# A change to a kernel

A Trainium2 kernel in Tile. Each change is traced through the code before it is run; then its result is given, and at the end why.

## The inputs

From the reference program:

~~~python
D_MODEL = 2048
BATCH = 1
SEQ = 512
DEPTH = 1
N_META = 16
CHUNK = 128
PAD = CHUNK - N_META
A_HEADS = 8
A_DK = 64
A_DV = 2 * A_DK
Q_W = A_HEADS * 2 * A_DK
V_W = A_HEADS * A_DV
D_SSM = D_MODEL
S_HEADDIM = 64
S_HEADS = D_SSM // S_HEADDIM
S_GROUPS = 4
S_HPG = S_HEADS // S_GROUPS
S_STATE = 128
S_CONV = 4
CONV_DIM = D_SSM + 2 * S_GROUPS * S_STATE
SPLIT_SIZES = [Q_W, Q_W, V_W, V_W, D_SSM, CONV_DIM, S_HEADS, D_MODEL, D_MODEL]
P_IN = sum(SPLIT_SIZES)
SPLIT_IDX = [int(v) for v in np.cumsum(SPLIT_SIZES)[:-1]]
EPS = 1e-6
NEG = -1e30
kernel_name = 'hybrid_diffattn_ssd_gated_merge'
_first_inputs = setup_inputs
_narrow_inputs = setup_inputs
~~~

The reference program's inputs, by name, type and shape:

~~~text
x: float32 [1, 512, 2048]
meta: float32 [16, 2048]
norm_g: float32 [1, 2048]
w_in: float32 [1, 2048, 13344]
conv_w: float32 [1, 4, 3072]
conv_b: float32 [1, 3072]
dt_bias: float32 [1, 32]
a_log: float32 [1, 32]
d_skip: float32 [1, 32]
ssm_norm_g: float32 [1, 2048]
lam_q1: float32 [1, 64]
lam_k1: float32 [1, 64]
lam_q2: float32 [1, 64]
lam_k2: float32 [1, 64]
subln_g: float32 [1, 128]
w_br_attn: float32 [1, 1024, 2048]
w_br_ssm: float32 [1, 2048, 2048]
w_out: float32 [1, 2048, 2048]
final_g: float32 [2048]
~~~

## The kernel

This version passes the check below. Parts that the changes do not touch are left out, as marked.

~~~python
from contextlib import ExitStack
import numpy as np
import concourse.bass as bass
import concourse.tile as tile
from concourse import mybir
from concourse._compat import with_exitstack
from concourse.masks import make_identity
F32 = mybir.dt.float32
F32R = mybir.dt.float32r
AF = mybir.ActivationFunctionType
ALU = mybir.AluOpType
PSUM = bass.MemoryType.PSUM
DRAM = bass.MemoryType.DRAM
P = 128
D = 2048
S = 512
M = 16
L = S + M
HL = L // 2
KT = D // P
NT = S // P
OUT = (KT, P, S)
EPS = 1e-6
NH = 8
NG = 4
HPG = 8
LAM_INIT = 0.2
FAR = 1e33
MA_FIRST = 4
C_Q, C_K, C_V, C_G, C_Z, C_X = 0, 1024, 2048, 3072, 4096, 6144
C_B, C_C, C_DT, C_MA, C_MS = 8192, 8704, 9216, 9248, 11296
ORDER = ("P1", "P5", "P6", "P7", "P4", "P2", "P3")
K_IN = (list(range(8)), list(range(8, 16)))
K_ATT = ([0, 2, 4, 6], [1, 3, 5, 7])
K_OUT = (list(range(0, KT, 2)), list(range(1, KT, 2)))
K_SSM = ([4 * g + j for g in range(NG) for j in range(2)], [4 * g + 2 + j for g in range(NG) for j in range(2)])
def plan():
    def gate(name, i):
        return (name, i, "S", "in", [({"ma": C_MA, "ms": C_MS, "z": C_Z}[name] + 256 * i, 256)])
    jobs = [("ma", 0, "F", "in", [(C_MA, 256)]), ("dt", 0, "F", "dt", [(0, P)])]
    for h in range(NH):
        jobs.append(("qk", h, "S", "in", [(C_Q + P * h, P), (C_K + P * h, P)]))
        jobs.append(("vg", h, "S", "in", [(C_V + P * h, P), (C_G + P * h, P)]))
    jobs += [gate("ma", i) for i in range(1, MA_FIRST)]
    for g in range(NG):
        jobs.append(("bc", g, "S", "in", [(C_B + P * g, P), (C_C + P * g, P)]))
    for j in range(8):
        jobs.append(("xs", j, "S", "in", [(C_X + 256 * j, 256)]))
    rest = [("ma", i) for i in range(MA_FIRST, 8)] + [("ms", i) for i in range(8)]
    for g in range(NG):
        jobs += [gate("z", 2 * g), gate("z", 2 * g + 1)]
        for _ in range((2, 2, 2, 6)[g]):
            jobs.append(gate(*rest.pop(0)))
    for i in range(8):
        jobs.append(("ya", i, "F", "att", [(256 * i, 256)]))
    for i in range(8):
        jobs.append(("ys", i, "S", "ssm", [(256 * i, 256)]))
    for i in range(8):
        jobs.append(("out", i, "S", "out", [(256 * i, 256)]))
    return jobs
def halves(mat):
    return {"in": K_IN, "att": K_ATT, "ssm": K_SSM, "out": K_OUT}[mat]
def pack_weights(mats):
    out = []
    for _, _, form, mat, cols in plan():
        w = mats[mat]
        w = np.concatenate([w[:, c:c + n] for c, n in cols], axis=1)
        w = w.reshape(-1, P, w.shape[1])
        if form == "S":
            k0, k1 = halves(mat)
            blocks = [w[k0, :, :P], w[k0, :, P:], w[k1, :, P:], w[k1, :, :P]]
            w = np.concatenate([b.transpose(1, 0, 2).reshape(P, -1) for b in blocks], axis=1)
            out.append(w.reshape(P, -1, 1024).transpose(1, 0, 2))
        else:
            kt = 1024 // w.shape[2]
            out.append(w.reshape(-1, kt, P, w.shape[2]).transpose(0, 2, 1, 3).reshape(-1, P, 1024))
    return np.ascontiguousarray(np.concatenate(out, axis=0))
@with_exitstack
def block_kernel(ctx, tc, t_in, out):
    nc = tc.nc
    act, dve, pool, pe, sp = nc.scalar, nc.vector, nc.gpsimd, nc.tensor, nc.sync
    wd = t_in["w_all"]
    jobs = plan()
    const = ctx.enter_context(tc.tile_pool(name="const", bufs=1))
    wp = ctx.enter_context(tc.tile_pool(name="wp", bufs=1))
    xb = ctx.enter_context(tc.tile_pool(name="xb", bufs=1))
    dram = ctx.enter_context(tc.tile_pool(name="dram", bufs=1, space=DRAM))
    pss = ctx.enter_context(tc.tile_pool(name="pss", bufs=1, space=PSUM))
    def side_ps():
        return pss.tile([P, 512], F32, tag="s", bufs=4, name="s_ps")
    def dense_ps():
        return psd.tile([P, 512], F32, tag="d", bufs=ps_bufs, name="d_ps")
    d_ths = dram.tile([KT, P, S], F32, name="d_ths")
    d_tha = dram.tile([KT, P, S], F32, name="d_tha")
    d_t1 = dram.tile([KT, P, S], F32, name="d_t1")
    d_yg = dram.tile([2, 2, P, 8, 256], F32, name="d_yg")
    d_oa = dram.tile([2, 2, P, 4, 256], F32, name="d_oa")
    d_acs = dram.tile([32, S], F32, name="d_acs")
    d_dt = dram.tile([32, L], F32, name="d_dt")
    d_x = dram.tile([24, P, L], F32, name="d_x")
    d_sz = dram.tile([KT, P, S], F32, name="d_sz")
    tiles_of = []
    n_tiles = 0
    for _, _, form, mat, _ in jobs:
        n = 2 if mat in ("att", "dt") else 4
        tiles_of.append(list(range(n_tiles, n_tiles + n)))
        n_tiles += n
    WB = 5
    wt = {}
    wstate = {"next": 0, "done": 0}
    def pump(most=1 << 30):
        while wstate["next"] < min(wstate["done"] + WB, n_tiles, most):
            i = wstate["next"]
            w = wp.tile([P, 1024], F32, tag="w", bufs=WB, name="w")
            sp.dma_start(w, wd[i])
            wt[i] = w
            wstate["next"] += 1
    def release(n=1):
        wstate["done"] += n
        pump()
    def split(src, n=512):
        h = wp.tile([P, 512], F32R, tag="wh", bufs=5, name="wh")
        l = wp.tile([P, 512], F32R, tag="wl", bufs=5, name="wl")
        act.activation(h[:, :n], src, AF.Copy)
        dve.tensor_tensor(l[:, :n], src, h[:, :n].bitcast(F32), ALU.subtract)
        return h, l
    def padd(dst, a, b):
        pool.tensor_tensor(dst, a, b, ALU.add)
    def psub(dst, a, b):
        pool.tensor_tensor(dst, a, b, ALU.subtract)
    def vsub(dst, a, b):
        dve.tensor_tensor(dst, a, b, ALU.subtract)
    def vadd(dst, a, b):
        dve.tensor_tensor(dst, a, b, ALU.add)
    def pmul(dst, a, b):
        pool.tensor_tensor(dst, a, b, ALU.mult)
    tasks, active = [], []
    pace = {"space": 4, "since": 1 << 30, "max": 3, "steps": 1}
    def run_side():
        pace["since"] += 1
        if tasks and len(active) < pace["max"] and pace["since"] >= pace["space"]:
            active.append(tasks.pop(0))
            pace["since"] = 0
        for g in list(active):
            if next(g, 0) is not None:
                active.remove(g)
    def drain():
        while tasks or active:
            run_side()
    xv = {}
    TOK = {"P1": "B11", "P5": "T1", "P6": "T2", "P7": "T3", "P4": "T4", "P2": "B21", "P3": "B22"}
    def strassen(ji, width, lo, dst, fin, add=None):
        mat = jobs[ji][3]
        kp = 4 if mat == "att" else 8
        nu = kp // 4
        st = {}
        add = add or padd
        def block(b, u):
            at = {"A11": 0, "A21": 1, "A22": 2, "A12": 3}[b] * nu + u
            return wt[tiles_of[ji][at // 2]][:, (at % 2) * 512:(at % 2 + 1) * 512]
        def sums(p, u):
            us = slice(u * 512, (u + 1) * 512)
            pump()
            if p == "P5":
                if u == 0:
                    st["S"] = wp.tile([P, 1024], F32, tag="S", bufs=1, name="S")
                padd(st["S"][:, us], block("A21", u), block("A22", u))
            elif p == "P6":
                psub(st["S"][:, us], st["S"][:, us], block("A11", u))
            elif p == "P7":
                psub(block("A21", u), block("A11", u), block("A21", u))
            elif p == "P3":
                psub(block("A12", u), block("A12", u), st["S"][:, us])
        def prep(p, u):
            pump()
            if p in ("P5", "P6"):
                return split(st["S"][:, u * 512:(u + 1) * 512])
            r = split(block({"P1": "A11", "P7": "A21", "P4": "A22", "P2": "A12", "P3": "A12"}[p], u))
            if u == nu - 1:
                release({"P7": 2, "P4": 1, "P3": 1}.get(p, 0))
            return r
        def ctile(tag):
            st[tag] = wp.tile([P, HL], F32, tag=tag, bufs=1, name=tag)
            return st[tag][:, :width]
        def quadrant(f, n, eng, a, b):
            d = dst(f, n)
            skip = width - d.shape[-1]
            eng(d, a[:, skip:width], b[:, skip:width])
            later(lambda: fin(f, n, d))
        def post(p, ps):
            a = ps[:, :width]
            if p == "P1":
                act.activation(ctile("c1"), a, AF.Copy)
            elif p == "P5":
                act.activation(ctile("c5"), a, AF.Copy)
            elif p == "P6":
                vadd(ctile("u2"), a, st["c1"][:, :width])
                add(ctile("u4"), st["u2"][:, :width], st["c5"][:, :width])
            elif p == "P7":
                vadd(ctile("u3"), a, st["u2"][:, :width])
                quadrant(1, 1, add, st["u3"], st["c5"])
            elif p == "P4":
                quadrant(1, 0, vadd, a, st["u3"])
            elif p == "P2":
                quadrant(0, 0, vadd, a, st["c1"])
            else:
                quadrant(0, 1, vadd, a, st["u4"])
        def mm(p, u, h, l):
            if u == 0:
                st["ps"] = dense_ps()
            ps = st["ps"]
            xh, xl = xv[TOK[p]]
            for k in range(4):
                kk = 4 * u + k
                ks = slice(k * P, (k + 1) * P)
                for i, (a, x) in enumerate(((h, xh), (h, xl), (l, xh))):
                    pe.matmul(ps[:, :width], lhsT=a[:, ks], rhs=x[:, kk, lo:lo + width],
                              start=(kk == 0 and i == 0), stop=(kk == kp - 1 and i == 2))
            if u == nu - 1:
                later(lambda: post(p, ps))
        for p in ORDER:
            for u in range(nu):
                yield (lambda p=p, u=u: sums(p, u)), (lambda p=p, u=u: prep(p, u)), (lambda hl, p=p, u=u: mm(p, u, *hl))
    def plain(ji, evac, lo=0, width=256, banks=None):
        mat = jobs[ji][3]
        nc_ = len(tiles_of[ji])
        st = {}
        def prep(c, u):
            pump()
            r = split(wt[tiles_of[ji][c]][:, u * 512:(u + 1) * 512])
            if u == 1:
                release(1)
            return r
        def tok(kk):
            if mat == "att":
                return ("B11", "B12") if kk % 2 == 0 else ("B21", "B22"), kk // 2
            return ("B11", "B12") if kk < 8 else ("B21", "B22"), kk % 8
        def mm(c, u, h, l):
            first, last = c == 0 and u == 0, c == nc_ - 1 and u == 1
            nf = 1 if mat == "dt" else 2
            kt = 4 // nf
            if first:
                st["b"] = banks() if banks else [dense_ps() for _ in range(2 * nf)]
            for f in range(nf):
                for n in range(2):
                    b = st["b"][2 * f + n]
                    for k in range(kt):
                        q, ki = tok(2 * kt * c + kt * u + k)
                        xh, xl = xv[q[n]]
                        cs = slice(k * nf * P + f * P, k * nf * P + (f + 1) * P)
                        for i, (a, x) in enumerate(((h, xh), (h, xl), (l, xh))):
                            pe.matmul(b[:, :width], lhsT=a[:, cs], rhs=x[:, ki, lo:lo + width],
                                      start=(first and k == 0 and i == 0), stop=(last and k == kt - 1 and i == 2))
                    if last:
                        evac(f, n, b[:, :width])
        for c in range(nc_):
            for u in range(2):
                yield None, (lambda c=c, u=u: prep(c, u)), (lambda hl, c=c, u=u: mm(c, u, *hl))
    SUMS, LOOK = 2, 3
    summed, waiting, posts = [], [], []
    def later(fn, units=1):
        posts.append([units, fn])
    def run_posts():
        due, rest = [], []
        for e in posts:
            e[0] -= 1
            (rest if e[0] >= 0 else due).append(e)
        posts[:] = rest
        for _, fn in due:
            fn()
    def run_unit():
        hl, mm, beside, after = waiting.pop(0)
        mm(hl)
        run_posts()
        if after is not None:
            later(after, 6)
        if beside:
            for _ in range(pace["steps"]):
                run_side()
    def prepare():
        prep, *rest = summed.pop(0)
        waiting.append((prep(), *rest))
        if len(waiting) > LOOK:
            run_unit()
    def dense(units, beside=True, after=None, before=None):
        units = list(units)
        for i, (sums, prep, mm) in enumerate(units):
            if len(summed) >= SUMS:
                prepare()
            if before and i in before:
                before[i]()
            if sums:
                sums()
            summed.append((prep, mm, beside, after if i == len(units) - 1 else None))
    def flush_units():
        while summed:
            prepare()
        while waiting:
            run_unit()
    def flush():
        flush_units()
        while posts:
            run_posts()
    job_at = {(j[0], j[1]): ji for ji, j in enumerate(jobs)}
    def cload(name, shape, pl=None):
        t = (pl or const).tile(shape, F32, name=f"c_{name}")
        sp.dma_start(t, t_in[name])
        return t
    def xslot(pl, tag, shape):
        n = shape[0] * shape[1]
        t = pl.tile([P, 8 * (256 if pl is yp else HL)], F32R, tag=tag, bufs={"x": 8, "y": 6}[tag], name=tag)
        return t[:, :n].rearrange("p (k n) -> p k n", k=shape[0])
    def xsplit(dst, src, ks):
        h, l = dst
        act.activation(h[:, ks], src, AF.Copy)
        dve.tensor_tensor(l[:, ks], src, h[:, ks].bitcast(F32), ALU.subtract)
    gn = cload("norm_g", [P, KT])
    actx = ExitStack()
    yp = None
    ps_bufs = 3
    psd = actx.enter_context(tc.tile_pool(name="psd", bufs=1, space=PSUM))
    pso = actx.enter_context(tc.tile_pool(name="pso", bufs=1, space=PSUM))
    xt = actx.enter_context(tc.tile_pool(name="xt", bufs=1))
    gq = actx.enter_context(tc.tile_pool(name="gq", bufs=2))
    stx = ExitStack()
    st0 = stx.enter_context(tc.tile_pool(name="st0", bufs=1))
    for v in ("B11", "T1", "B22", "B21"):
        xv[v] = tuple(xslot(xb, "x", (8, HL)) for _ in range(2))
    for v in ("B12",):
        xv[v] = tuple(xslot(xt, "y", (8, HL)) for _ in range(2))
    quad = {}
    HK = (slice(0, 4), slice(4, 8))
    G = lambda v: gn[:, 0:8] if v[1] == "1" else gn[:, 8:16]
    def quad_load(pl, v, i, tag):
        q = pl.tile([P, 8, HL], F32, tag=tag, name=f"q_{v}")
        for ks in HK:
            sp.dma_start(q[:, ks], t_in["xT"][i, :, ks])
        return q
    for i, v in enumerate(("B11", "B12", "B22", "B21")):
        quad[v] = quad_load(st0, v, i, "q" + v)
        pump(i + 1)
    def gmul(eng, v, ks):
        q = quad[v][:, ks]
        g4 = G(v)[:, ks].unsqueeze(2).to_broadcast([P, 4, HL])
        if eng is act:
            for k in range(ks.start, ks.stop):
                act.activation(quad[v][:, k], quad[v][:, k], AF.Copy, scale=G(v)[:, k:k + 1])
        elif eng is pool:
            pmul(q, q, g4)
        else:
            dve.tensor_tensor(q, q, g4, ALU.mult)
    q11, q12, q22, q21 = (quad[v] for v in ("B11", "B12", "B22", "B21"))
    def raw(v, ks, eng):
        gmul(eng, v, ks)
        xsplit(xv[v], quad[v][:, ks], ks)
    def x_pair(va, vb, ks, ea, eb):
        raw(va, ks, ea)
        raw(vb, ks, eb)
    def x_t(v, d, p, m, eng):
        for ks in HK:
            eng.tensor_tensor(d[:, ks], p[:, ks], m[:, ks], ALU.subtract)
            xsplit(xv[v], d[:, ks], ks)
    ident = const.tile([P, P], F32, name="ident")
    make_identity(nc, ident)
    ones = const.tile([P, 1], F32, name="ones")
    pool.memset(ones, 1.0)
    mhalf = const.tile([P, 8], F32, name="mhalf")
    pool.memset(mhalf, -0.5)
    rb = const.tile([P, 2, HL], F32, name="rb")
    r5 = const.tile([P, NT + 1], F32, name="r5")
    rh5 = const.tile([P, NT + 1], F32, name="rh5")
    ss = const.tile([P, NT + 1, 2], F32, name="ss")
    s5 = const.tile([P, NT + 1], F32, name="s5")
    nlam = const.tile([P, 1], F32, name="nlam")
    ls = const.tile([P, 2], F32, name="ls")
    gat = cload("subln_g", [P, 1])
    def token_scale():
        dve.memset(ss, 0.0)
        for t in range(NT):
            xw = xslot(xt, "y", (1, D))[:, 0].bitcast(F32)
            sp.dma_start(xw, t_in["x"][t * P:(t + 1) * P])
            for i in range(2):
                act.activation(xw[:, 1024 * i:1024 * (i + 1)], xw[:, 1024 * i:1024 * (i + 1)], AF.Square,
                               accum_out=ss[:, t, i:i + 1])
        for i in range(2):
            xw = wp.tile([P, 1024], F32, tag="S", bufs=1, name="S")[:M]
            sp.dma_start(xw, t_in["meta"][:, 1024 * i:1024 * (i + 1)])
            act.activation(xw, xw, AF.Square, accum_out=ss[:M, NT, i:i + 1])
        dve.tensor_reduce(s5, ss, mybir.AxisListType.X, ALU.add)
        dve.tensor_scalar(s5, s5, 1.0 / D, EPS, ALU.mult, ALU.add)
        pool.tensor_tensor(r5, s5, mhalf[:, :NT + 1], ALU.pow)
        dve.tensor_scalar(rh5, r5, 0.5, None, ALU.mult)
        ps = side_ps()
        for t in range(NT):
            pe.matmul(ps[:, t * P:(t + 1) * P], lhsT=r5[:, t:t + 1].to_broadcast([P, P]), rhs=ident,
                      start=True, stop=True)
        act.activation(rb[:, :, 8:], ps.rearrange("p (n t) -> p n t", n=2), AF.Copy)
        ps = side_ps()
        pe.matmul(ps[:, :M], lhsT=r5[:M, NT:NT + 1].to_broadcast([M, P]), rhs=ident[:M, :M],
                  start=True, stop=True)
        act.activation(rb[:, :, :8], ps[:, :M].rearrange("p (n t) -> p n t", n=2), AF.Copy)
        lv = st0.tile([P, 4, 64], F32, name="lv")
# ... lines 403 to 407 left out
        dve.scalar_tensor_tensor(nlam, ls[:, 1:2], -LAM_INIT, ls[:, 0:1], ALU.add, ALU.subtract)
        dve.tensor_scalar(gat, gat, 0.5 * (1.0 - LAM_INIT), None, ALU.mult)
    def rbr(n):
        return rb[:, n, 8:]
    def to_natural(dst, d, n):
        pmul(dst[:, 8 * n:8 * n + 8], d[:, :8], rb[:, n, :8])
        pmul(dst[:, M + 256 * n:M + 256 * (n + 1)], d[:, 8:], rb[:, n, 8:])
    def gate_job(name, idx, spill):
        th = {}
        def dst(f, n):
            if f not in th:
                th[f] = gq.tile([P, S], F32, tag="gth", bufs=2, name="gth")
            return th[f][:, 256 * n:256 * (n + 1)]
        def fin(f, n, d):
            def squash():
                act.activation(d, d, AF.Tanh, scale=0.5)
                act.activation(d, d, AF.Copy, scale=0.5, bias=0.5)
                if (f, n) in ((1, 0), (0, 1)):
                    sp.dma_start(spill[2 * idx + f], th[f])
            pmul(d, d, rbr(n))
            later(squash, 3)
        return strassen(job_at[name, idx], 256, 8, dst, fin, vadd)
    def copy_out(f, n, b):
        if n == 0:
            gath[f] = gq.tile([P, S], F32, tag="gth", bufs=2, name="gth")
# ... lines 433 to 437 left out
        def squash():
            act.activation(d, d, AF.Tanh, scale=0.5)
            act.activation(d, d, AF.Copy, scale=0.5, bias=0.5)
            if n == 1:
                sp.dma_start(d_tha[f], gath[f])
        later(lambda: pmul(d, d, rbr(n)), 12)
        later(squash, 15)
    gath = {}
    dense(plain(job_at["ma", 0], copy_out, 8, 256, lambda: [dense_ps() for _ in range(3)] + [side_ps()]), before={
        0: lambda: x_pair("B11", "B12", HK[0], dve, act), 1: lambda: x_pair("B11", "B12", HK[1], dve, act),
        2: lambda: x_pair("B21", "B22", HK[0], dve, act), 3: lambda: x_pair("B21", "B22", HK[1], dve, act),
        4: lambda: x_t("T1", q11, q12, q11, dve),
        5: token_scale})
    dtc = st0.tile([P, L], F32, tag="xh", name="xh")[:32]
    def dt_out(f, n, b):
        act.activation(dtc[:, HL * n:HL * (n + 1)], b[:32], AF.Copy)
        def scaled():
            d = dtc[:, HL * n:HL * (n + 1)]
            dve.tensor_tensor(d, d, rb[:32, n], ALU.mult)
            sp.dma_start(d_dt[:, 8 * n:8 * n + 8], d[:, :8])
            sp.dma_start(d_dt[:, M + 256 * n:M + 256 * (n + 1)], d[:, 8:])
        later(scaled, 14)
    def late(v, d, p, m, eng):
        xv[v] = tuple(xslot(xt, "y", (8, HL)) for _ in range(2))
        x_t(v, d, p, m, eng)
# ... lines 463 to 469 left out
    ab = atx.enter_context(tc.tile_pool(name="att", bufs=2))
    tb = ab.tile([P, 912], F32, tag="tb", bufs=1, name="tb")
# ... lines 472 to 475 left out
    def qk_job(hd, qT, kT):
        scale = -0.125 * 2.0 ** (hd + 1)
        def dst(f, n):
            if f == 0:
                return qT[:, 256 * n:256 * (n + 1)]
            return ab.tile([P, HL], F32, tag="ct", bufs=2, name="ct")
        def fin(f, n, d):
            if f == 0:
                dve.scalar_tensor_tensor(d, d, scale, rbr(n), ALU.mult, ALU.mult)
            else:
                to_natural(kT, d, n)
        return strassen(job_at["qk", hd], HL, 0, dst, fin)
    def vg_job(hd, vT, sg):
        def dst(f, n):
            if f == 1:
                return sg[:, 256 * n:256 * (n + 1)]
            return ab.tile([P, HL], F32, tag="ct", bufs=2, name="ct")
        def fin(f, n, d):
            if f == 1:
                th = ab.tile([P, 256], F32, tag="gt", bufs=2, name="gt")
                pmul(d, d, rbr(n))
                later(lambda: act.activation(th, d, AF.Tanh, scale=0.5), 3)
                later(lambda: dve.scalar_tensor_tensor(d, th, 1.0, d, ALU.add, ALU.mult), 4)
                return
            to_natural(vT, d, n)
        return strassen(job_at["vg", hd], HL, 0, dst, fin)
    def attn_rows(hd, i, qT, kT, vt, hs):
# ... lines 503 to 506 left out
        if i == 0:
            hs["sm"] = ab.tile([P, 2, NT], F32, tag="sm", bufs=2, name="sm")
            hs["o"] = pso.tile([P, NT, P], F32, tag="o", bufs=1, name="o_ps")
        sm, o_ps = hs["sm"], hs["o"]
        mn = ab.tile([P, 4], F32, tag="mn", bufs=3, name="mn")
        pr, pq = [], {}
        def scores(m):
            ms = slice(64 * m, 64 * m + 64)
            pq[m] = [side_ps()[:, :n0], side_ps()[:, :n - n0] if n > n0 else None]
            pe.matmul(pq[m][0], lhsT=qT[ms, i * P:(i + 1) * P], rhs=kT[ms, :n0], start=True, stop=True)
            if n > n0:
                pe.matmul(pq[m][1], lhsT=qT[ms, i * P:(i + 1) * P], rhs=kT[ms, n0:n], start=True, stop=True)
        def biased(m):
            s_ = ab.tile([P, L], F32, tag="sc", bufs=SC, name="sc")
            dve.tensor_tensor_reduce(out=s_[:, :n0], in0=pq[m][0], in1=tb[:, to:to + n0], scale=1.0,
                                     scalar=FAR, op0=ALU.add, op1=ALU.min, accum_out=mn[:, m:m + 1])
            if n > n0:
                dve.tensor_tensor_reduce(out=s_[:, n0:n], in0=pq[m][1], in1=tb[:, to + n0:to + n], scale=1.0,
                                         scalar=FAR, op0=ALU.add, op1=ALU.min, accum_out=mn[:, 2 + m:3 + m])
            pr.append(s_)
# ... lines 527 to 545 left out
        cc = ab.tile([P, 1], F32, tag="cc", bufs=2, name="cc")
# ... lines 547 to 551 left out
        at = ab.tile([P, 4, P], F32, tag="at", bufs=1, name="at")
        ax = ab.tile([M, P], F32, tag="ax", bufs=1, name="ax")
# ... lines 554 to 566 left out
    def attn_out(hd, sg, hs):
        for _ in range(4):
            yield
        sm, o_ps = hs["sm"], hs["o"]
        ssq = ab.tile([P, NT], F32, tag="ssq", bufs=2, name="ssq")
        r0 = ab.tile([P, NT], F32, tag="r0", bufs=2, name="r0")
        og = ab.tile([P, NT, P], F32, tag="og", bufs=1, name="og")
# ... lines 574 to 592 left out
    def v_tokens(vT, vt):
        ps = side_ps()
        for j in range(4):
            pe.transpose(ps[:, j * P:(j + 1) * P], vT[:, j * P:(j + 1) * P], ident)
        px = side_ps()
        pe.transpose(px[:M, :P], vT[:, 4 * P:], ident)
        yield
        act.activation(vt[:, 0:4, :], ps, AF.Copy)
        act.activation(vt[:M, 4, :], px[:M, :P], AF.Copy)
        yield
    SC = 2
    def head_tasks(hd, qT, kT, vT, vt, sg):
        hs = {}
        tasks.append(v_tokens(vT, vt))
        for i in range(NT):
            tasks.append(attn_rows(hd, i, qT, kT, vt, hs))
        tasks.append(attn_out(hd, sg, hs))
    for hd in range(NH):
        qT = ab.tile([P, S], F32, tag="qT", bufs=2, name="qT")
        kT = ab.tile([P, L], F32, tag="kT", bufs=2, name="kT")
        vT = ab.tile([P, L], F32, tag="vT", bufs=1, name="vT")
        vt = ab.tile([P, 5, P], F32, tag="vt", bufs=2, name="vt")
        sg = ab.tile([P, S], F32, tag="sg", bufs=2, name="sg")
        dense(qk_job(hd, qT, kT))
        dense(vg_job(hd, vT, sg), after=lambda a=(hd, qT, kT, vT, vt, sg): head_tasks(*a))
# ... lines 618 to 622 left out
    with tc.tile_pool(name="conv", bufs=2) as sb:
# ... lines 624 to 627 left out
        def conv(raw, ft):
            v = sb.tile([P, L], F32, tag="cv", bufs=3, name="cv")
            th = sb.tile([P, L], F32, tag="cth", bufs=2, name="cth")
            def taps():
                for j in (2, 1, 0):
                    dve.scalar_tensor_tensor(v, raw[:, j:j + L], cw[:, ft, j:j + 1], v, ALU.mult, ALU.add)
            def gated():
                dve.scalar_tensor_tensor(v, th, 1.0, v, ALU.add, ALU.mult)
                sp.dma_start(d_x[ft], v)
# ... lines 637 to 640 left out
        def conv_job(ji, fts):
            raws = {}
            def dst(f, n):
                return sb.tile([P, HL], F32, tag="ct", bufs=3, name="ct")
            def fin(f, n, d):
                if f not in raws:
                    raws[f] = sb.tile([P, L + 3], F32, tag="raw", bufs=3, name="raw")
                    pool.memset(raws[f][:, 0:3], 0.0)
                to_natural(raws[f][:, 3:], d, n)
                if (f, n) in ((1, 0), (0, 1)):
                    later(lambda: conv(raws[f], fts[f]), 2)
            return strassen(ji, HL, 0, dst, fin)
# ... lines 653 to 658 left out
    ssc = sctx.enter_context(tc.tile_pool(name="ssc", bufs=1))
    sb = sctx.enter_context(tc.tile_pool(name="ssd", bufs=2))
    tri = ssc.tile([P, P], F32, name="tri")
# ... lines 662 to 668 left out
    dtx = sb.tile([P, 8 * P], F32, tag="mm", bufs=2, name="mm")[:32, :L]
    sp.dma_start(dtx, d_dt)
    dtk = ssc.tile([P, 5, 32], F32, name="dtk")
    acs = ssc.tile([P, 5, 32], F32, name="acs")
    eac = ssc.tile([P, 5, 32], F32, name="eac")
    dec = ssc.tile([P, 5, 32], F32, name="dec")
    dds = ssc.tile([P, 5, 32], F32, name="dds")
# ... lines 676 to 714 left out
    acT = sb.tile([P, 8 * P], F32, tag="mm", bufs=2, name="mm")[:32, :S]
    act.activation(acT, ps[:32, :], AF.Copy)
    sp.dma_start(d_acs, acT)
    def z_job(idx):
        th, sz = {}, {}
        def dst(f, n):
            if f not in sz:
                sz[f] = gq.tile([P, S], F32, tag="gth", bufs=2, name="gth")
            return sz[f][:, 256 * n:256 * (n + 1)]
        def fin(f, n, d):
            t = sb.tile([P, 256], F32, tag="zt", bufs=1, name="zt")
            def gated():
                dve.scalar_tensor_tensor(d, t, 1.0, d, ALU.add, ALU.mult)
                if (f, n) in ((1, 0), (0, 1)):
                    sp.dma_start(d_sz[2 * idx + f], sz[f])
            dve.scalar_tensor_tensor(d, d, 0.5, rbr(n), ALU.mult, ALU.mult)
            later(lambda: act.activation(t, d, AF.Tanh), 2)
            later(gated, 3)
        return strassen(job_at["z", idx], 256, 8, dst, fin, vadd)
    def ssd_group(g):
        hs = slice(g * HPG, (g + 1) * HPG)
        fs_ = slice(4 * g, 4 * g + 4)
        def bc(ap2):
            return ap2.unsqueeze(2).to_broadcast([ap2.shape[0], HPG, 64])
        def v3(ap2):
            return ap2.rearrange("p (h d) -> p h d", h=HPG)
        def load(c):
# ... lines 742 to 744 left out
            r["x"] = sb.tile([P, 4, P], F32, tag="lx", bufs=2, name="lx")
            r["bc"] = sb.tile([P, 2, P], F32, tag="lb", bufs=2, name="lb")
# ... lines 747 to 749 left out
            if c > 0:
                r["mm"] = sb.tile([P, HPG, P], F32, tag="mm", bufs=2, name="mm")
                sp.dma_start(r["mm"], d_acs[hs, (c - 1) * P:c * P].unsqueeze(0).to_broadcast([P, HPG, P]))
            return r
        cur = {}
        def chunk(c):
# ... lines 756 to 769 left out
            if c > 0:
                pe.matmul(pb[:, P:2 * P], lhsT=bT, rhs=cT, start=True, stop=True)
                mm = now["mm"]
            yield
            xc = sb.tile([P, 512], F32, tag="xc", bufs=1, name="xc")
            act.activation(xc[:n], ps[:n], AF.Copy)
            if c < NT:
                btok = sb.tile([P, P], F32, tag="btok", bufs=1, name="btok")
                act.activation(btok[:n], pb[:n, 0:P], AF.Copy)
            if c > 0:
                cbm = sb.tile([P, P], F32, tag="cbm", bufs=1, name="cbm")
                dve.tensor_tensor(cbm, pb[:, P:2 * P], tri, ALU.mult)
                xdt = sb.tile([P, 512], F32, tag="xdt", bufs=1, name="xdt")
                dve.tensor_tensor(v3(xdt), v3(ps), bc(dtk[:, c, hs]), ALU.mult)
            yield
            if c > 0:
                for h in range(HPG):
                    act.activation(mm[:, h, :], mm[:, h, :], AF.Relu, scale=-1.0,
                                   bias=acs[:, c, g * HPG + h:g * HPG + h + 1])
                act.activation(mm, mm, AF.Exp, scale=-1.0)
            if c < NT:
                xdd = sb.tile([P, 512], F32, tag="xdd", bufs=1, name="xdd")
# ... lines 792 to 795 left out
            yield
            s_prev = cur.get("s")
            if c > 0:
                gz = sb.tile([P, 4, P], F32, tag="lz", bufs=2, name="lz")
                sp.dma_start(gz, d_sz[fs_, :, (c - 1) * P:c * P].rearrange("f p t -> p f t"))
                off = side_ps()
                pe.matmul(off, lhsT=cT, rhs=s_prev, start=True, stop=True)
                dve.tensor_tensor(mm, mm, cbm.unsqueeze(1).to_broadcast([P, HPG, P]), ALU.mult)
            if c < NT:
                st_ps = side_ps()
                pe.matmul(st_ps, lhsT=btok[:n], rhs=xdd[:n], start=True, stop=True)
                s_new = sb.tile([P, 512], F32, tag="state", bufs=2, name="state")
                cur["s"] = s_new
# ... lines 809 to 811 left out
            if c > 0:
                y = sb.tile([P, 512], F32, tag="y", bufs=1, name="y")
# ... lines 814 to 822 left out
            for h in range(HPG):
                pe.matmul(dg[:, h * 64:(h + 1) * 64], lhsT=mm[:, h, :], rhs=xdt[:, h * 64:(h + 1) * 64],
                          start=True, stop=True)
            yield
            dve.tensor_tensor(y, dg, y, ALU.add)
# ... lines 828 to 834 left out
            yield
            act.activation(y, gz.rearrange("p f t -> p (f t)"), AF.Square)
            yield
            padd(y[:, :256], y[:, :256], y[:, 256:])
            padd(y[:, :P], y[:, :P], y[:, P:256])
            yield
            pq = pso.tile([P, P], F32, tag="o", bufs=1, name="n_ps")
            pe.matmul(pq[:, 0:1], lhsT=y[:, :P], rhs=ones, start=True, stop=True)
            yield
            sq = sb.tile([P, 1], F32, tag="sq", bufs=2, name="sq")
            dve.tensor_scalar(sq, pq[:, 0:1], 1.0 / 512.0, EPS, ALU.mult, ALU.add)
            pool.tensor_tensor(sq, sq, mhalf[:, 0:1], ALU.pow)
            yield
            pr = pso.tile([P, P], F32, tag="o", bufs=1, name="n_ps")
            pe.matmul(pr[:, :P], lhsT=sq.to_broadcast([P, P]), rhs=ident, start=True, stop=True)
            yield
            for f in range(4):
# ... lines 852 to 857 left out
        for c in range(NT + 1):
            tasks.append(chunk(c))
    oq = {}
    def att_quarter(v):
        s_ = xslot(xb, "x", (8, 256))
        xatt[v] = (s_[:, 0:4], s_[:, 4:8])
        for o in (slice(0, 2), slice(2, 4)):
            xsplit(xatt[v], oq[v][:, o], o)
    xatt = {}
    pace["space"] = 10
    order = [j[:2] for j in jobs]
    rest = order[order.index(("z", 0)):order.index(("ya", 0))]
    for name, i in rest[:-1]:
        if name == "z":
            dense(z_job(i), after=(lambda g=i // 2: ssd_group(g)) if i % 2 else None)
        else:
            dense(gate_job(name, i, d_tha if name == "ma" else d_ths))
    drain()
    sctx.close()
    yst = actx.enter_context(tc.tile_pool(name="yst", bufs=1))
    for v, (kh, t) in (("B11", (0, 0)), ("B12", (0, 1)), ("B21", (1, 0)), ("B22", (1, 1))):
        oq[v] = yst.tile([P, 4, 256], F32, name=f"oq{v}")
        sp.dma_start(oq[v], d_oa[kh, t])
    name, i = rest[-1]
    dense(gate_job(name, i, d_ths), before={8 + j: (lambda v=v: att_quarter(v))
                                            for j, v in enumerate(("B11", "B12", "B21", "B22"))})
    flush()
    xv.update(xatt)
    actx.close()
    ps_bufs = 4
    psd = ctx.enter_context(tc.tile_pool(name="psd2", bufs=1, space=PSUM))
    yp = ctx.enter_context(tc.tile_pool(name="yp", bufs=1))
    gp = ctx.enter_context(tc.tile_pool(name="gp", bufs=2))
    def mtile(name):
        return yp.tile([P, 8, 256], F32, tag="m", bufs=4, name=name)
    def ya_job(idx):
        t = {}
        def evac(f, n, b):
            if n == 0:
                t[f] = gp.tile([P, S], F32, tag=("cth", "cv")[idx % 2], bufs=2, name="cth")
                sp.dma_start(t[f], d_tha[2 * idx + f])
            d = t[f][:, 256 * n:256 * (n + 1)]
            dve.tensor_tensor(d, b, d, ALU.mult)
            if n == 1:
                sp.dma_start(d_t1[2 * idx + f], t[f])
        return plain(job_at["ya", idx], evac)
    def ys_job(idx, mq):
        t = {}
        def dst(f, n):
            if f not in t:
                t[f] = (gp.tile([P, S], F32, tag="cth", bufs=2, name="cth"),
                        gp.tile([P, S], F32, tag="cv", bufs=2, name="cv"))
                sp.dma_start(t[f][0], d_ths[2 * idx + f])
                sp.dma_start(t[f][1], d_t1[2 * idx + f])
            return mq[f, n][:, idx]
        def fin(f, n, d):
            ns = slice(256 * n, 256 * (n + 1))
            pmul(d, d, t[f][0][:, ns])
            vadd(d, d, t[f][1][:, ns])
        return strassen(job_at["ys", idx], 256, 0, dst, fin, vadd)
    xy = {v: tuple(xslot(yp, "y", (8, 256)) for _ in range(2)) for v in ("B11", "T1", "T2")}
    def ssm_operands():
        parts = [slice(0, 4), slice(4, 8)]
        qs = []
        for kh, t in ((0, 0), (0, 1), (1, 1), (1, 0)):
            qs.append(mtile("yq"))
            for o in parts:
                sp.dma_start(qs[-1][:, o], d_yg[kh, t][:, o])
                yield
        y11, y12, y22, y21 = qs
        for v, d, (p, m) in (("B11", y11, (None, None)), ("T1", y11, (y12, y11)), ("T2", y11, (y22, y11)),
                             ("T3", y12, (y22, y12)), ("T4", y11, (y21, y11)), ("B21", y21, (None, None)),
                             ("B22", y22, (None, None))):
            if v not in xy:
                xy[v] = tuple(xslot(xb, "x", (8, 256)) for _ in range(2))
            for o in parts:
                if p is not None:
                    (psub if v in ("T3", "T2") else vsub)(d[:, o], p[:, o], m[:, o])
                xsplit(xy[v], d[:, o], o)
                yield
    prep_ys = ssm_operands()
    tasks.append(prep_ys)
    for i in range(8):
        dense(ya_job(i))
    flush()
    drain()
    xv.update(xy)
    mq = {fn: mtile(f"mq{fn[0]}{fn[1]}") for fn in ((1, 1), (1, 0), (0, 0), (0, 1))}
    m11, m12, m21, m22 = mq[0, 0], mq[0, 1], mq[1, 0], mq[1, 1]
    xo = {}
    def out_operand(v, *parts):
        if v not in xo:
            xo[v] = tuple(xslot(yp, "y", (8, 256)) if v in ("B11", "T1", "T2") else xslot(xb, "x", (8, 256))
                          for _ in range(2))
        d, p, m = {"B11": (m11, None, None), "T1": (m11, m12, m11), "T2": (m11, m22, m11),
                   "T3": (m12, m22, m12), "T4": (m11, m21, m11), "B21": (m21, None, None),
                   "B22": (m22, None, None)}[v]
        for o in parts:
            if p is not None:
                (psub if v in ("T2", "T3") else vsub)(d[:, o], p[:, o], m[:, o])
            xsplit(xo[v], d[:, o], o)
    most, tail = (slice(0, 3), slice(3, 6)), (slice(6, 8),)
    early = {7 + 2 * j: (lambda v=v: out_operand(v, *most)) for j, v in enumerate(("B11", "T1", "T2", "T3"))}
    for i in range(8):
        dense(ys_job(i, mq), before=early if i == 7 else None)
    flush()
    def late_operands(*vs):
        for v in vs:
            out_operand(v, *(tail if v in ("B11", "T1", "T2", "T3") else (slice(0, 4), slice(4, 8))))
            xv[v] = xo[v]
    fg = cload("final_g", [P, KT], gp)
    sqa = gp.tile([P, 2, 256], F32, tag="cv", bufs=2, name="sqa")
    sqs = gp.tile([P, 2, 256], F32, tag="cv", bufs=2, name="sqs")
    pool.memset(sqa, 0.0)
    res = []
    def out_job(idx):
        xr = []
        for f in range(2):
            xr.append(gp.tile([P, 2, 256], F32, tag="cth", bufs=2, name="xr"))
            h, k = divmod(2 * idx + f, 8)
            for n in range(2):
                sp.dma_start(xr[f][:, n], t_in["xT"][{0: n, 1: 3 - n}[h], :, k, 8:])
        def dst(f, n):
            if len(res) <= idx // 2:
                res.append(yp.tile([P, 4, S], F32, tag="m", bufs=4, name="res"))
            return res[-1][:, 2 * (idx % 2) + f, 256 * n:256 * (n + 1)]
        def fin(f, n, d):
            ft = 2 * idx + f
            sq = sqs[:, (f + n) % 2]
            ends = idx == 7 and f == 0
            add = vadd if ends else padd
            def summed():
                add(sqa[:, n], sqa[:, n], sq)
                act.activation(d, d, AF.Copy, scale=fg[:, ft:ft + 1])
                if ends:
                    final(n)
            add(d, d, xr[f][:, n])
            later(lambda: act.activation(sq, d, AF.Square), 2)
            later(summed, 3)
        return strassen(job_at["out", idx], 256, 0, dst, fin, vadd)
    def final(n):
        fr = gp.tile([P, 2], F32, tag="fr", bufs=2, name="fr")
        rf = gp.tile([P, 256], F32, tag="rf", bufs=1, name="rf")
        ps = side_ps()
        for j in range(2):
            pe.matmul(ps[:, j:j + 1], lhsT=sqa[:, n, j * P:(j + 1) * P], rhs=ones, start=True, stop=True)
        dve.tensor_scalar(fr, ps[:, 0:2], 1.0 / D, EPS, ALU.mult, ALU.add)
        pool.tensor_tensor(fr, fr, mhalf[:, 0:2], ALU.pow)
        def spread():
            pb = side_ps()
            for j in range(2):
                pe.matmul(pb[:, j * P:(j + 1) * P], lhsT=fr[:, j:j + 1].to_broadcast([P, P]), rhs=ident,
                          start=True, stop=True)
            act.activation(rf, pb[:, :256], AF.Copy)
            ns = slice(256 * n, 256 * (n + 1))
            for q, (a, b, eng) in ((0, (0, 2, pool)), (1, (0, 4, dve)), (0, (2, 4, pool)), (2, (0, 4, dve)),
                                   (3, (0, 4, dve))):
                r = res[q][:, a:b, ns]
                eng.tensor_tensor(r, r, rf.unsqueeze(1).to_broadcast([P, b - a, 256]), ALU.mult)
                sp.dma_start(out[4 * q + a:4 * q + b, :, ns].rearrange("f p t -> p f t"), r)
        later(spread, 2)
    early = {0: ("B11", "T1"), 1: ("T2",), 2: ("T3",), 3: ("T4",), 5: ("B21",), 7: ("B22",)}
    for i in range(8):
        dense(out_job(i), before={k: (lambda v=v: late_operands(*v)) for k, v in early.items()} if i == 0 else None)
    flush()
def _laid_out(inp):
    a = {k: np.asarray(v) for k, v in inp.items()}
    w_in = a["w_in"][0]
    x = a["x"][0]
    hT = [np.concatenate([a["meta"][8 * n:8 * n + 8], x[256 * n:256 * n + 256]], axis=0).T.reshape(KT, P, HL)
          for n in range(2)]
    xT = np.stack([hT[n][k:k + 8].transpose(1, 0, 2) for k, n in ((0, 0), (0, 1), (8, 1), (8, 0))])
    o = {
        "w_all": pack_weights({"in": w_in, "dt": np.pad(w_in[:, C_DT:C_DT + 32], ((0, 0), (0, P - 32))), "att": a["w_br_attn"][0], "ssm": a["w_br_ssm"][0], "out": a["w_out"][0]}),
        "xT": xT,
        "x": x,
        "meta": a["meta"],
        "norm_g": a["norm_g"][0].reshape(KT, P).T,
        "conv_w": a["conv_w"][0].reshape(4, 24, P).transpose(2, 1, 0),
        "conv_b": a["conv_b"][0].reshape(24, P).T,
        "dt_bias": np.broadcast_to(a["dt_bias"][0], (P, 32)),
        "a_log": np.broadcast_to(a["a_log"][0], (P, 32)),
        "d_skip": np.repeat(a["d_skip"][0], 64).reshape(KT, P).T,
        "ssm_g": a["ssm_norm_g"][0].reshape(KT, P).T,
        "subln_g": a["subln_g"][0].reshape(P, 1),
        "lam": np.broadcast_to(np.stack([a["lam_q1"][0], a["lam_k1"][0], a["lam_q2"][0], a["lam_k2"][0]]), (P, 4, 64)),
        "final_g": a["final_g"].reshape(KT, P).T,
    }
    return {k: np.ascontiguousarray(v) for k, v in o.items()}
def kernel(**inputs):
    import concourse.bacc as bacc
    from concourse.bass_utils import run_bass_kernel_spmd
    nc = bacc.Bacc("TRN2", target_bir_lowering=False, num_devices=1)
    arrays, t_in = {}, {}
    for name, a in _laid_out(inputs).items():
        arrays[f"in_{name}"] = a
        t_in[name] = nc.dram_tensor(f"in_{name}", a.shape, mybir.dt.from_np(a.dtype), kind="ExternalInput").ap()
    out = nc.dram_tensor("out_0", OUT, F32, kind="ExternalOutput").ap()
    with tile.TileContext(nc, schedule_with_timeline_sim=True) as tc:
        block_kernel(tc, t_in, out)
    r = run_bass_kernel_spmd(nc, [arrays], core_ids=[0])
    return np.ascontiguousarray(r.results[0]["out_0"].reshape(D, S).T).reshape(1, S, D)
~~~

## The check

Each version is built for the chip and then run in the instruction-level simulator with its race detector on. The run must end, and the outputs must be finite and agree with the reference within bounds. A version can fail by a data race, a semaphore race, a deadlock, NaN or inf, wrong values, a read of memory that it has not written, or a refusal by the build. The simulator fills memory that was never written with NaN and refuses most reads of bytes that still belong to an earlier tile. Tile gives a tile its slot at its first write; tiles of one tag take their slots in the order in which the code first writes them, while other ready work may be reordered; a deadlock over slots is found when the kernel is built. The race detector takes semaphore waits and drains, with what follows from them, as order. Queue order serves between TensorE's matmuls and transposes, except in the row-tile case below; on another engine it does not order a compute instruction's write after an earlier compute instruction's read, whatever the distance. It also counts as data races, when nothing orders them, two engines on one PSUM bank and 32-partition quadrant, reads included; two matmuls from different row tiles of one tiling mode into one bank and quadrant; and two Pool instructions in which different Q7 cores both read or both write the same 16 partitions, the cores being counted from each operand's start partition. A wait on an engine's compute instruction covers its earlier compute instructions. Most reads of SBUF or PSUM bytes last written under another tensor's name are refused, padding included.

## Change 1, to the kernel above

~~~diff
--- before.py
+++ after.py
@@ -56,7 +56,7 @@
     for i in range(8):
         jobs.append(("ys", i, "S", "ssm", [(256 * i, 256)]))
     for i in range(8):
-        jobs.append(("out", i, "S", "out", [(256 * i, 256)]))
+        jobs.append(("out", i, "F" if i in (0, 7) else "S", "out", [(256 * i, 256)]))
     return jobs
 def halves(mat):
     return {"in": K_IN, "att": K_ATT, "ssm": K_SSM, "out": K_OUT}[mat]
@@ -221,29 +221,29 @@
         for p in ORDER:
             for u in range(nu):
                 yield (lambda p=p, u=u: sums(p, u)), (lambda p=p, u=u: prep(p, u)), (lambda hl, p=p, u=u: mm(p, u, *hl))
-    def plain(ji, evac, lo=0, width=256, banks=None):
+    def plain(ji, evac, lo=0, width=256, banks=None, by_half=False):
         mat = jobs[ji][3]
         nc_ = len(tiles_of[ji])
         st = {}
-        def prep(c, u):
+        def prep(c, u, last=True):
             pump()
             r = split(wt[tiles_of[ji][c]][:, u * 512:(u + 1) * 512])
-            if u == 1:
+            if u == 1 and last:
                 release(1)
             return r
         def tok(kk):
-            if mat == "att":
+            if mat in ("att", "out"):
                 return ("B11", "B12") if kk % 2 == 0 else ("B21", "B22"), kk // 2
             return ("B11", "B12") if kk < 8 else ("B21", "B22"), kk % 8
-        def mm(c, u, h, l):
+        def mm(c, u, h, l, ns=(0, 1)):
             first, last = c == 0 and u == 0, c == nc_ - 1 and u == 1
             nf = 1 if mat == "dt" else 2
             kt = 4 // nf
             if first:
-                st["b"] = banks() if banks else [dense_ps() for _ in range(2 * nf)]
+                st["b"] = banks() if banks else [dense_ps() for _ in range(len(ns) * nf)]
             for f in range(nf):
-                for n in range(2):
-                    b = st["b"][2 * f + n]
+                for n in ns:
+                    b = st["b"][len(ns) * f + (n if len(ns) == 2 else 0)]
                     for k in range(kt):
                         q, ki = tok(2 * kt * c + kt * u + k)
                         xh, xl = xv[q[n]]
@@ -253,6 +253,13 @@
                                       start=(first and k == 0 and i == 0), stop=(last and k == kt - 1 and i == 2))
                     if last:
                         evac(f, n, b[:, :width])
+        if by_half:
+            for n in range(2):
+                for c in range(nc_):
+                    for u in range(2):
+                        yield None, (lambda c=c, u=u, n=n: prep(c, u, n == 1)), (
+                            lambda hl, c=c, u=u, n=n: mm(c, u, *hl, ns=(n,)))
+            return
         for c in range(nc_):
             for u in range(2):
                 yield None, (lambda c=c, u=u: prep(c, u)), (lambda hl, c=c, u=u: mm(c, u, *hl))
@@ -947,24 +954,26 @@
     xo = {}
     def out_operand(v, *parts):
         if v not in xo:
-            xo[v] = tuple(xslot(yp, "y", (8, 256)) if v in ("B11", "T1", "T2") else xslot(xb, "x", (8, 256))
+            xo[v] = tuple(xslot(yp, "y", (8, 256)) if v in ("B11", "B12", "B21", "T4") else xslot(xb, "x", (8, 256))
                           for _ in range(2))
-        d, p, m = {"B11": (m11, None, None), "T1": (m11, m12, m11), "T2": (m11, m22, m11),
-                   "T3": (m12, m22, m12), "T4": (m11, m21, m11), "B21": (m21, None, None),
-                   "B22": (m22, None, None)}[v]
+        d, p, m = {"B11": (m11, None, None), "B12": (m12, None, None), "B21": (m21, None, None),
+                   "B22": (m22, None, None), "T1": (m11, m12, m11), "T2": (m11, m22, m11),
+                   "T3": (m12, m22, m12), "T4": (m11, m21, m11)}[v]
         for o in parts:
             if p is not None:
                 (psub if v in ("T2", "T3") else vsub)(d[:, o], p[:, o], m[:, o])
             xsplit(xo[v], d[:, o], o)
-    most, tail = (slice(0, 3), slice(3, 6)), (slice(6, 8),)
-    early = {7 + 2 * j: (lambda v=v: out_operand(v, *most)) for j, v in enumerate(("B11", "T1", "T2", "T3"))}
+    QV = ("B11", "B12", "B21", "B22")
+    early = {7 + 2 * j: (lambda v=v: out_operand(v, slice(0, 3), slice(3, 6))) for j, v in enumerate(QV)}
     for i in range(8):
         dense(ys_job(i, mq), before=early if i == 7 else None)
     flush()
-    def late_operands(*vs):
-        for v in vs:
-            out_operand(v, *(tail if v in ("B11", "T1", "T2", "T3") else (slice(0, 4), slice(4, 8))))
-            xv[v] = xo[v]
+    for v in QV:
+        out_operand(v, slice(6, 8))
+    xv.update(xo)
+    def late_operand(v):
+        out_operand(v, slice(0, 4), slice(4, 8))
+        xv[v] = xo[v]
     fg = cload("final_g", [P, KT], gp)
     sqa = gp.tile([P, 2, 256], F32, tag="cv", bufs=2, name="sqa")
     sqs = gp.tile([P, 2, 256], F32, tag="cv", bufs=2, name="sqs")
@@ -981,19 +990,26 @@
             if len(res) <= idx // 2:
                 res.append(yp.tile([P, 4, S], F32, tag="m", bufs=4, name="res"))
             return res[-1][:, 2 * (idx % 2) + f, 256 * n:256 * (n + 1)]
-        def fin(f, n, d):
+        def finish(f, n, d):
             ft = 2 * idx + f
             sq = sqs[:, (f + n) % 2]
-            ends = idx == 7 and f == 0
-            add = vadd if ends else padd
+            ends = idx == 7 and f == 1
             def summed():
-                add(sqa[:, n], sqa[:, n], sq)
+                (vadd if ends else padd)(sqa[:, n], sqa[:, n], sq)
                 act.activation(d, d, AF.Copy, scale=fg[:, ft:ft + 1])
                 if ends:
                     final(n)
-            add(d, d, xr[f][:, n])
-            later(lambda: act.activation(sq, d, AF.Square), 2)
-            later(summed, 3)
+            later(lambda: act.activation(sq, d, AF.Square), 1)
+            later(summed, 2)
+        def fin(f, n, d):
+            padd(d, d, xr[f][:, n])
+            later(lambda: finish(f, n, d))
+        def evac(f, n, b):
+            d = dst(f, n)
+            vadd(d, b, xr[f][:, n])
+            finish(f, n, d)
+        if idx in (0, 7):
+            return plain(job_at["out", idx], evac, by_half=idx == 7)
         return strassen(job_at["out", idx], 256, 0, dst, fin, vadd)
     def final(n):
         fr = gp.tile([P, 2], F32, tag="fr", bufs=2, name="fr")
@@ -1016,9 +1032,11 @@
                 eng.tensor_tensor(r, r, rf.unsqueeze(1).to_broadcast([P, b - a, 256]), ALU.mult)
                 sp.dma_start(out[4 * q + a:4 * q + b, :, ns].rearrange("f p t -> p f t"), r)
         later(spread, 2)
-    early = {0: ("B11", "T1"), 1: ("T2",), 2: ("T3",), 3: ("T4",), 5: ("B21",), 7: ("B22",)}
+    early = {0: {0: "T1", 2: "T2", 4: "T3"}, 1: {1: "T4"}}
     for i in range(8):
-        dense(out_job(i), before={k: (lambda v=v: late_operands(*v)) for k, v in early.items()} if i == 0 else None)
+        dense(out_job(i), before={k: (lambda v=v: late_operand(v)) for k, v in early.get(i, {}).items()})
+        if i == 0:
+            flush_units()
     flush()
 def _laid_out(inp):
     a = {k: np.asarray(v) for k, v in inp.items()}
~~~

### Trace

1. The diff in order.
- `plan()`: out jobs 0 and 7 get form "F", which alters the weight packing only. The tile count stays 4 each.
- `plain`: adds `by_half`, which makes two passes over the job's 4 w tiles, releases only in the second, and opens 2 "d" banks per pass. `tok` sends "out" to the even/odd k pairs.
- `out_operand`: tag "y" (bufs 6) now serves B11, B12, B21 and T4. Tag "x" (bufs 8) serves B22, T1, T2 and T3. B12 is new.
- `early` for the ys jobs: slices 0:3 and 3:6 of the four quadrants. Slice 6:8 follows `flush`. `xv.update(xo)` is added.
- `finish`/`fin`/`evac`: new delays, engine choices and `ends`. Out jobs 0 and 7 go through `plain`.
- Final loop: T1, T2 and T3 before units 0, 2 and 4 of job 0, T4 before unit 1 of job 1, and `flush_units()` after job 0.

2. Weight layout for form "F". The width is 256, so `kt = 1024 // 256 = 4` k tiles go in each w tile. In `mm`, nf=2 and kt=2. The index `2*kt*c + kt*u + k` gives 0 for c=0,u=0,k=0, then 9 for c=2,u=0,k=1, then 15 for c=3,u=1,k=1. Column slice `k*nf*P + f*P` picks k tile and feature half. Both agree with the packing.

3. Does `tok` name the right operand? `ys_job` puts feature tile 2*idx+f in `mq[f, n][:, idx]`. Even kk is f=0, giving m11/m12 = B11/B12 at kk//2. Odd kk gives m21/m22 = B21/B22. The mapping is right, and job 7 reads all four names.

4. Weight tiles in `by_half`. Before job 7 all earlier tiles have been released by their preps, so `done + WB` covers its last 4 tiles. Pass n=0 reads tiles 0..3 without release, and pass n=1 reads them again and releases. Four of five "w" slots are held and no later tile exists. That closes.

5. PSUM. Job 0 takes `len(ns)*nf = 4` banks, and `ps_bufs = 4`. Job 7 takes 2 for n=0 and 2 for n=1. In the second pass `len(ns)==1`, so `st["b"][f]` is indexed correctly. `first` restarts with `start` on fresh banks in each pass. Two banks for `f` are separate tiles, so neither `start` clears the other. "s" has 4 in `pss`, giving 8 banks in all, unchanged.

6. Early operands during ys job 7. At index i, `prepare` moves unit i-2 into `waiting`, and unit i-5 runs. At i=7 unit 2 has run, so old `xy["B11"]` (units 0,1) has had its last reader. At i=9 unit 4 has run, and old T1 (2,3) is finished. At i=11 unit 6 has run, and old T2 (4,5) is finished. At i=13 unit 8 has run, and old T3 on "x" (6,7) is finished. So B11, B12, B21 take the six "y" slots and B22 takes two "x" slots without a cycle. The mq columns 0..5 come from jobs 0..5 and are written by then. Columns 6:8 come after `flush`.

7. "x" afterwards: T1, T2, T3 take six more. Their predecessors are old T4, B21 and B22, whose readers are all in ys job 7. Eight tiles meet eight slots, so that closes.

8. "y" afterwards: who gives T4 its two slots? `xslot` still has `bufs={"x": 8, "y": 6}[tag]`. The xo tiles of tag "y" are B11 h/l, B12 h/l, B21 h/l and T4 h/l: eight tiles on six slots. T4's first write is in `late_operand("T4")` before unit 1 of job 1. It must wait for one of the six to lose its last reader.

9. When are those last readers? B11 is read by P1 of jobs 1..6 and by pass n=0 of job 7. B21 is read by P2 of jobs 1..6 and by pass n=0 of job 7. For B12, job 0 reads it, and job 7 does too: `idx in (0, 7)` returns `plain`, whose pass n=1 takes `xv[q[1]]`, that is B12 for even kk. Nothing between replaces `xv["B12"]`: the only later assignment is `xv[v] = xo[v]` in `late_operand`, for T1 to T4. So `flush_units()` after job 0 issues one set of B12 readers, but not the last.

10. Could job 7's readers run before T4 is needed? P4 of job 1 has `TOK["P4"] = "T4"`, so its matmuls wait for T4. Job 7's matmuls need splits in tags "wh" and "wl" with 5 slots each, first written in code order. Jobs 1 to 6 have 14 units each in front. The splits from job 1's P4 units are held by matmuls that cannot start, and those of the P2 and P3 units behind them by matmuls into later banks of tag "d", which are first written in code order after P4's, so five slots fill and later splits cannot be placed. Its w tiles are likewise released only through those splits. Reordering other ready work does not reach job 7.
The cycle is: T4's write needs a "y" slot; the slot needs job 7's matmuls; these need wh/wl slots behind job 1's P4; P4 needs T4.

11. Is the count consistent with the passing code? There xo had B11, T1, T2 in "y" (6) and T3, T4, B21, B22 in "x" (8): 14 tiles, 14 slots. The new set has 16 tiles, all eight pairs live at once from job 1 to job 7.

12. Remaining places. `res[0]` (tag "m", 4 slots) is first written by job 0's `evac`. m22's last readers are B22's splits and T3, both emitted before unit 4, so that slot is free. The in-place chain T1 = m12-m11, T2 = m22-T1, T3 = m22-m12, T4 = m21-T2 keeps its order, and B11 and B12 are fully split before it. In `evac`, `vadd` has one PSUM input and one SBUF input, legal on VectorE. Delays 1 and 2 keep square before sum. `ends` at f=1 puts `final(n)` after the f=0 sum of that n, since posts of equal delay run in order. xr slots of tag "cth" are freed by the previous job's adds. None of these fails.

13. Weighing: data layout, banks, weights and final sums close. The "y" tag does not: a seventh tile is requested while six stay live until job 7, and its consumer is ahead of job 7. This depends on no timing, so the forecast is a slot deadlock, met when the kernel is scheduled at build.

Verdict before the run: it deadlocks (chance of passing: 4 in 100).

### Result

The version deadlocked.

~~~text
DeadlockException: Deadlock detected!
Tile y_21399 (needed by I-21402, InstActivation from kernel.py::322) is waiting for a slot of tag 'y' (without tag= or offset=, a tile's tag is its name) of pool 'yp' (bufs=6); all of that tag's slots are held by y_20877, y_20878, y_20923, y_20924, y_20968, y_20969.
Tile xr_21606 (needed by I-21607, InstDMACopy from kernel.py::988) is waiting for a slot of tag 'cth' of pool 'gp' (bufs=2); all of that tag's slots are held by xr_21393, xr_21396.
Tile w_21632 (needed by I-21633, InstDMACopy from kernel.py::115) is waiting for a slot of tag 'w' (without tag= or offset=, a tile's tag is its name) of pool 'wp' (bufs=5); all of that tag's slots are held by w_21232, w_21290, w_21510, w_21512, w_21549.
Tile wh_21628 (needed by I-21630, InstActivation from kernel.py::124) is waiting for a slot of tag 'wh' (without tag= or offset=, a tile's tag is its name) of pool 'wp' (bufs=5); all of that tag's slots are held by wh_21529, wh_21545, wh_21568, wh_21585, wh_21612.
If the tiles on a line above must be live at the same time, raise bufs= for their tag or give some of them another tag.
  line 1074, in kernel: with tile.TileContext(nc, schedule_with_timeline_sim=True) as tc:
~~~

## Trying a fix

Steps 8 to 10 found it: y_21399 is T4's first split, and the six held "y" slots are the pairs of B11, B12 and B21. The lines on xr, w and wh follow. Separately, job 0's four squares overwrite two `sqs` halves before `summed`.

~~~diff
--- before.py
+++ after.py
@@ -100,4 +100,5 @@
     d_x = dram.tile([24, P, L], F32, name="d_x")
     d_sz = dram.tile([KT, P, S], F32, name="d_sz")
+    d_m12 = dram.tile([P, 8, 256], F32, name="d_m12")
     tiles_of = []
     n_tiles = 0
@@ -972,6 +973,17 @@
         out_operand(v, slice(6, 8))
     xv.update(xo)
+    sp.dma_start(d_m12, m12)
+    saved = []
     def late_operand(v):
-        out_operand(v, slice(0, 4), slice(4, 8))
+        if v == "load":
+            saved.append(xslot(xb, "x", (8, 256)).bitcast(F32))
+            sp.dma_start(saved[0], d_m12)
+            return
+        if v == "B12":
+            xo[v] = tuple(xslot(xb, "x", (8, 256)) for _ in range(2))
+            for o in (slice(0, 4), slice(4, 8)):
+                xsplit(xo[v], saved[0][:, o], o)
+        else:
+            out_operand(v, slice(0, 4), slice(4, 8))
         xv[v] = xo[v]
     fg = cload("final_g", [P, KT], gp)
@@ -1008,5 +1020,8 @@
             d = dst(f, n)
             vadd(d, b, xr[f][:, n])
-            finish(f, n, d)
+            if idx == 0 and f == 1:
+                later(lambda: finish(f, n, d))
+            else:
+                finish(f, n, d)
         if idx in (0, 7):
             return plain(job_at["out", idx], evac, by_half=idx == 7)
@@ -1033,5 +1048,5 @@
                 sp.dma_start(out[4 * q + a:4 * q + b, :, ns].rearrange("f p t -> p f t"), r)
         later(spread, 2)
-    early = {0: {0: "T1", 2: "T2", 4: "T3"}, 1: {1: "T4"}}
+    early = {0: {0: "T1", 2: "T2", 4: "T3"}, 1: {1: "T4"}, 7: {0: "load", 4: "B12"}}
     for i in range(8):
         dense(out_job(i), before={k: (lambda v=v: late_operand(v)) for k, v in early.get(i, {}).items()})
~~~

The first B12 pair now ends with job 0, so T4 gets its slots. B12 is saved in DRAM before T3 overwrites `m12`. In job 7 it needs three "x" slots, and T1, T2 and T3 leave six, their readers being issued by then. SBUF does not grow. Delaying f=1 in job 0 puts its squares after the f=0 sums. The risks are the DMA into a bitcast slot and another hidden fault; both look smaller than the gain. Chance of passing: 85 in 100.

The patched version passed the check.

The run confirms that the slot cycle is gone. The patch cures the fault: job 1 to 6 no longer hold a "B12" pair, and job 7 rebuilds it. Both `plain` jobs and `by_half` stay. The price is the tile `d_m12`, two transfers and a second split of `m12`. The run did not test the delay for f == 1 alone, so it does not prove that hunk was needed.

## Why change 1 failed

The rule is that a tile holds its slot until its last access. The number of slots comes from the code's `bufs`, and the message names the holders. Before the change fourteen operand tiles met fourteen slots, so no out operand waited for another one's last reader.

The code shows a second fault. A scratch slot must be summed before the next square takes it. In job 0 one `mm` call evacuates four quadrants, and `(f + n) % 2` gives them two halves of `sqs`. All four squares fall due in one `run_posts`, before any `summed`. The sum for n = 0 then takes the square of (1, 1) in place of (0, 0), and the sum for n = 1 that of (1, 0) in place of (0, 1). `strassen` spaces its quadrants by two units, which had kept this apart.

On a chip. The build stops while the instructions are being ordered, so no program exists and nothing reaches a chip.

The trace in hindsight. Steps 8 to 10 decided it and hold. Recounted and true: 14 tiles on 14 slots before, 16 tiles after, 14 units per job, k indices 0, 9 and 15, unit i-5 run at index i. One clause of step 11 is false: "all eight pairs live at once from job 1 to job 7". T1 to T4 have their last readers in job 6, since `plain` reads only the four B names. The patched version rests on that: "B12" comes back in slots that T1 to T3 have left. Step 12 is right that "Delays 1 and 2 keep square before sum", but its "None of these fails" is false for job 0: four squares share two halves of `sqs` before the first sum. For the same reason step 13 is wrong to count the final sums among what closes. Step 7 is also loose where it says that the readers of the old T4, B21 and B22 "are all in ys job 7": every ys job reads them, and only their last readers are in job 7. The slot finding depends on none of these. The result settles that no reordering frees a "y" slot. No step rested on left-out lines.

To carry over. When a change gives an operand a later reader or moves operands between tags, count the tiles of each tag against its `bufs` at the first write of each new tile. Then see whether the reader that would free a slot stands behind the work that waits for it. When it also makes several results finish at once, count the scratch slots that they share.
